# A change to a kernel

A Trainium2 kernel in raw Bass. Each change is traced through the code before it is run; then its result is given, and at the end why.

## The inputs

From the reference program:

~~~python
D_MODEL = 1024
BATCH = 1
SEQ = 256
DEPTH = 2
GRID_W = 64
CTX_LEN = 256
N_MIXERS = 4
DIFF_MIXER = 0
NA_MIXER = 1
GQA_MIXER = 2
CONV_MIXER = 3
HEAD_DIM = 64
ATTN_SCALE = HEAD_DIM ** -0.5
DIFF_HEADS = D_MODEL // (2 * HEAD_DIM)
NA_HEADS = D_MODEL // HEAD_DIM
NA_WR = 8
NA_WC = 16
NA_QC = 16
NA_KC = NA_QC + NA_WC
GQA_Q_HEADS = D_MODEL // HEAD_DIM
GQA_KV_HEADS = 4
GQA_GROUP = GQA_Q_HEADS // GQA_KV_HEADS
ROPE_THETA = 10000.0
Q_BLOCK = 128
CONV_WIDTH = 3
N_EXPERTS = 16
N_GROUPS = 4
GROUP_SIZE = N_EXPERTS // N_GROUPS
GROUP_SCORE_TOPK = 2
TOPK_GROUPS = 1
TOP_K = 2
EXPERT_FF = 512
NORM_EPS = 1e-6
NEG_INF = -1e30
kernel_name = 'hybrid_interleaved_diffusion_trunk_shared_router_moe'
_drawn_inputs = setup_inputs
def setup_inputs(seed: int = 0) -> dict:
    key = jax.random.key(seed)
    keys = iter(jax.random.split(key, 64))
    def nrm(shape, scale):
        return jax.random.normal(next(keys), shape, jnp.float32) * scale
    def gain(shape):
        return 1.0 + nrm(shape, 0.02)
    n_a, n_b, n_c, n_d = (len(range(m, DEPTH, N_MIXERS)) for m in range(N_MIXERS))
    d = D_MODEL
    fan = d ** -0.5
    return {
        'x': nrm((BATCH, SEQ, d), 1.0),
        'c': nrm((BATCH, d), 1.0),
        'ctx': nrm((BATCH, CTX_LEN, d), 1.0),
        'c_ctx': nrm((d,), 1.0),
        'ada_w': nrm((DEPTH, d, 6 * d), 0.5 * fan),
        'ada_b': nrm((DEPTH, 6 * d), 0.02),
        'norm1_g': gain((DEPTH, d)),
        'norm2_g': gain((DEPTH, d)),
        'final_norm_g': gain((d,)),
        'diff_w_qkv': nrm((n_a, d, 3 * d), fan),
        'diff_w_o': nrm((n_a, d, d), fan),
        'diff_lambda_q1': nrm((n_a, HEAD_DIM), 0.1),
        'diff_lambda_k1': nrm((n_a, HEAD_DIM), 0.1),
        'diff_lambda_q2': nrm((n_a, HEAD_DIM), 0.1),
        'diff_lambda_k2': nrm((n_a, HEAD_DIM), 0.1),
        'diff_subln_g': gain((n_a, 2 * HEAD_DIM)),
        'na_w_qkv': nrm((n_b, d, 3 * d), fan),
        'na_w_o': nrm((n_b, d, d), fan),
        'na_rpb': nrm((n_b, NA_HEADS, 2 * NA_WR - 1, 2 * NA_WC - 1), 0.1),
        'gqa_w_qkv': nrm((n_c, d, (GQA_Q_HEADS + 2 * GQA_KV_HEADS) * HEAD_DIM), fan),
        'gqa_w_o': nrm((n_c, GQA_Q_HEADS * HEAD_DIM, d), fan),
        'gqa_q_norm_g': gain((n_c, HEAD_DIM)),
        'gqa_k_norm_g': gain((n_c, HEAD_DIM)),
        'conv_w_in': nrm((n_d, d, 3 * d), fan),
        'conv_w': nrm((n_d, CONV_WIDTH, d), CONV_WIDTH ** -0.5),
        'conv_w_out': nrm((n_d, d, d), fan),
        'router_w': nrm((d, N_EXPERTS), fan),
        'router_bias': nrm((N_EXPERTS,), 0.01),
        'moe_w_gate': nrm((DEPTH, N_EXPERTS, d, EXPERT_FF), fan),
        'moe_w_up': nrm((DEPTH, N_EXPERTS, d, EXPERT_FF), fan),
        'moe_w_down': nrm((DEPTH, N_EXPERTS, EXPERT_FF, d), EXPERT_FF ** -0.5),
    }
def setup_inputs(seed=0):
    import zlib
    import numpy as np
    out = dict(_drawn_inputs(seed))
    spreads = {}
    factors = {'final_norm_g': 9.164, 'diff_subln_g': 3.757, 'na_rpb': 25.848}
    for name, (base, spread) in spreads.items():
        noise = np.random.default_rng([zlib.crc32(name.encode()), seed]).standard_normal(out[name].shape)
        drawn = base * np.exp(spread * noise) if base else spread * noise
        out[name] = jnp.asarray(drawn.astype(out[name].dtype))
    for name, factor in factors.items():
        out[name] = (out[name] * factor).astype(out[name].dtype)
    return out
~~~

## The kernel

This version passes the check below. Parts that the changes do not touch are left out, as marked.

~~~python
import math
from contextlib import ExitStack
import numpy as np
import concourse.bass as bass
from concourse import mybir
F32 = mybir.dt.float32
F32R = mybir.dt.float32r
I32 = mybir.dt.int32
ALU = mybir.AluOpType
ACT = mybir.ActivationFunctionType
X_AXIS = mybir.AxisListType.X
P = 128
D = 1024
KC = D // P
SEQ = 256
CTX = 256
LAYERS = 2
TILES = (SEQ + CTX) // P
CTX_TILES = CTX // P
GRID_W = 64
GRID_H = SEQ // GRID_W
HD = 64
SCALE = HD ** -0.5
EPS = 1e-6
DIFF_HEADS = D // (2 * HD)
NA_HEADS = D // HD
NA_WR, NA_WC = 8, 16
# ... lines 28 to 30 left out
N_EXP, N_GRP = 16, 4
# ... lines 32 to 36 left out
SLOTS = 32
GROUPS = P // SLOTS
MAX_BLOCKS = N_EXP + (2 * (SEQ + CTX) - N_EXP) // SLOTS
BLK_COLS = MAX_BLOCKS + 3
ROUND = 1.5 * 2.0 ** 23
SET_KB = (0, 48, 96)
H_KB, R_KB, ARENA_KB = 144, 160, 184
TILES_OF = [list(range(TILES)), list(range(CTX_TILES, TILES))]
# ... lines 45 to 54 left out
def constants():
# ... lines 56 to 73 left out
    row, col = (tok // GRID_W).astype(np.float32), (tok % GRID_W).astype(np.float32)
# ... lines 75 to 80 left out
    valid = (keys >= c0) & (keys < c0 + NA_WC)
# ... lines 82 to 84 left out
def build_trunk(nc, x, c, ctx, c_ctx, ada_w, ada_b, norm1_g, norm2_g, final_norm_g, diff_w_qkv, diff_w_o,
# ... lines 86 to 88 left out
    with ExitStack() as stack:
        def sb(name, shape, dt=F32):
            return stack.enter_context(nc.sbuf_tensor(name, shape, dt))
        def sem(name):
            return stack.enter_context(nc.semaphore(name))
# ... lines 94 to 111 left out
        ao = over("ao", SET_KB[2] + 32, [P, TILES, D])
# ... lines 113 to 117 left out
        bias = over("bias", R_KB, [P, NA_HEADS, 6, GRID_W])
# ... lines 119 to 121 left out
        resid = sb("resid", [P, TILES, D])
# ... lines 123 to 131 left out
        stat = sb("stat", [P, 4, 4 * DIFF_HEADS])
# ... lines 133 to 141 left out
        ps = stack.enter_context(nc.psum_tensor("ps", [P, 8, 512], F32))
# ... lines 143 to 145 left out
        lam_products = small_in[:, 4 * P:4 * P + 2 * HD].rearrange("p (a b) -> p a b", b=HD)
        def tm(l, t):
            if l == 0:
                return tm_all[:, t]
# ... lines 150 to 157 stand in the diff
        NORM_AT = {"1 of 0": 0, "sub": TILES, "2 of 0": TILES + 1, "1 of 1": 2 * TILES + 1, "2 of 1": 3 * TILES + 1}
        def norm_step(name):
            return NORM_AT[name] + 1
        def squares(name):
            return {"1 of 0": 1, "2 of 0": TILES + 1, "1 of 1": 3 * TILES + 1, "2 of 1": 4 * TILES + 1}[name]
        FG = FF // GROUPS
        DG = D // GROUPS
        def moe_part(at, n):
            return moe[:, at:at + n]
        rt = moe_part(0, 1024).rearrange("p (i w) -> p i w", w=TILES * N_EXP)
        oh_slot = moe_part(1024, 2 * TILES * SLOTS).rearrange("p (q s) -> p q s", s=SLOTS)
        oh_blk = moe_part(1280, 2 * TILES * BLK_COLS).rearrange("p (q s) -> p q s", s=BLK_COLS)
        ones = moe_part(2080, P)
        blk_none = moe_part(1024, DG)
        blk_in = [moe_part(2208 + b * DG, DG) for b in range(2)]
        blk_inT = moe_part(2720, DG).rearrange("p (k s) -> p k s", s=SLOTS)
        blk_silu, blk_act = moe_part(2976, FG), moe_part(3104, FG)
        blk_actT = moe_part(3232, FG).rearrange("p (k s) -> p k s", s=SLOTS)
        blk_out = [moe_part(3360 + b * DG, DG) for b in range(2)]
# ... lines 177 to 180 left out
        def const(name, n=None):
            lo, hi = CONST_AT[name]
            return cst[:, lo:hi]
        ident = const("ident")
# ... lines 185 to 191 left out
        s_bias_done = sem("bias_masked")
# ... lines 193 to 207 left out
        s_rows = sem("rows_loaded")
# ... lines 209 to 233 left out
        s_wm = [sem(f"wo_products_{l}") for l in range(LAYERS)]
        s_we = [sem(f"wo_added_{l}") for l in range(LAYERS)]
        s_h = [sem(f"h2_ready_{l}") for l in range(LAYERS)]
        s_hst = [sem(f"h2_stored_{l}") for l in range(LAYERS)]
# ... lines 238 to 245 stand in the diff
        s_rk = [sem(f"ranks_{l}") for l in range(LAYERS)]
        s_oh = [sem(f"slot_marks_{l}") for l in range(LAYERS)]
        s_tab = [sem(f"slot_table_{l}") for l in range(LAYERS)]
        s_idx = [sem(f"plan_ready_{l}") for l in range(LAYERS)]
# ... lines 250 to 257 left out
        m_ix = [sem(f"block_indices_{l}") for l in range(LAYERS)]
# ... lines 259 to 277 left out
        for l in range(LAYERS):
            groups = (range(6), (2, 3, 4, 5, 0, 1))[l]
            jobs = [(g, t) for g in groups for t in (TILES_OF[l] if g < 2 else range(TILES))]
# ... lines 281 to 288 left out
            def add_qkv(g, slot):
                last = max(n for n, (gg, _) in enumerate(jobs) if gg == g)
# ... lines 291 to 334 left out
        def split_weights(eng, l, p, half):
# ... lines 336 to 340 left out
            if eng is nc.scalar:
# ... lines 342 to 347 left out
                eng.copy(high, strip(l, st)[:, ks]).then_inc(s_whi, 1)
# ... lines 349 to 352 left out
        def split_inputs(eng, l, s, half):
            ks, cols = slice(half * KC // 2, (half + 1) * KC // 2), slice(s * CTX, s * CTX + (CTX, SEQ)[s])
            number = sum(HALF_INPUTS[:l]) + 2 * s + half
            if eng is nc.scalar:
                for copied in (s_heA, s_heD):
                    eng.wait_ge(copied[l], s * KC // 2 + (half + 1) * KC // 4)
                eng.copy(x_high[:, ks, cols], hT[:, ks, cols]).then_inc(s_xhi, 1)
# ... lines 360 to 364 left out
        def stream_in(eng, l, s):
            for half in range(2):
                j = 2 * half + (eng is nc.vector)
                eng.wait_ge(s_ht[l][s], j + 1)
                for c in range(2):
# ... lines 370 to 372 left out
                    shift, scale = mod[:, l, k, s:s + 1], mod[:, l, KC + k, s:s + 1]
                    if eng is nc.scalar:
                        eng.activation(dst, src, ACT.Identity, bias=shift, scale=scale).then_inc(s_heA[l], 1)
                    else:
                        eng.tensor_scalar(dst, src, scale, shift, ALU.mult, ALU.add).then_inc(s_heD[l], 1)
# ... lines 378 to 400 left out
        NT = [len(t) for t in TILES_OF]
        HALF = D // 2
        def scaled(l, m):
            return sum(NT[:l]) + m + 1
# ... lines 405 to 408 left out
        def _(sp):
# ... lines 410 to 428 left out
            sp.dma_start(resid[:, 0:CTX_TILES], ctx.rearrange("a (t p) d -> p (a t) d", p=P)).then_inc(s_x, 16)
            sp.dma_start(resid[:, CTX_TILES:TILES], x.rearrange("a (t p) d -> p (a t) d", p=P)).then_inc(s_x, 16)
            for j in range(2, ADA_QKV + 1):
                load_strip(0, j)
            for i, v in enumerate((diff_lambda_q1, diff_lambda_k1, diff_lambda_q2, diff_lambda_k2)):
# ... lines 434 to 436 left out
            def load_rows(l, targets):
                for i, piece, s in targets:
                    src = bass.AP(mod_dram[l], (piece * KC * 2 + s) * P, [[0, P], [2 * P, KC], [1, P]])
                    sp.dma_start(rows[:, i].rearrange("p (k n) -> p k n", n=P), src).then_inc(s_rows, 16)
# ... lines 441 to 458 left out
            def later_expert(l, e, which):
                blocks = sp.value_load(plan[0:1, bass.ds(e - 2, 1)], min_val=1, max_val=MAX_BLOCKS)
                for w, used in enumerate((m_gu, m_gu, m_dn)):
# ... lines 462 to 464 left out
            def load_experts(l):
# ... lines 466 to 468 left out
                for w, used, value in ((0, s_wm, 2 * NT[l] - 1), (1, s_wm, 2 * NT[l])):
                    sp.wait_ge(used[l], value)
                    expert_weights(l, w, 2, 2)
                if l == 0:
# ... lines 473 to 479 stand in the diff
                    for which in range(3):
                        later_expert(l, 3 * i + 3 + which, which)
                later_expert(l, N_EXP - 1, 0)
                return (sp.value_load(plan[0:1, N_EXP - 1:N_EXP], min_val=1, max_val=MAX_BLOCKS),
                        sp.value_load(plan[0:1, N_EXP + 1:], min_val=N_EXP // 2, max_val=(MAX_BLOCKS + 1) // 2))
            def load_expert_rows(l, pairs):
# ... lines 486 to 488 left out
                for m, t in enumerate(TILES_OF[l]):
# ... lines 490 to 500 left out
            for j, used in enumerate((m_gu, m_gu, m_dn)):
# ... lines 502 to 504 left out
            sp.wait_ge(s_cb[0], NT[0])
            for par in range(2):
                for h in range(NA_HEADS):
                    src = bass.AP(na_rpb.tensor, h * RPB_H * RPB_W + (NA_WR - 1 - 2 - par) * RPB_W + NA_WC - GRID_W,
                                  [[1, GRID_W], [RPB_W, 6], [1, GRID_W]])
                    sp.dma_start(bias[par * GRID_W:(par + 1) * GRID_W, h], src).then_inc(s_bias, 16)
# ... lines 511 to 519 left out
            load_rows(1, [(i, piece, 1) for i, piece in enumerate((2, 3, 4, 5))])
# ... lines 521 to 523 left out
            for m, t in enumerate(TILES_OF[1]):
                sp.wait_ge(s_fin, m + 1)
                sp.dma_start(out[0, m * P:(m + 1) * P, :], heads_out(1, t)).then_inc(s_out, 16)
            sp.wait_ge(s_out, 16 * NT[1])
        @block.gpsimd
        def _(pool):
            def in_turn():
                pool.sem_inc(s_turn, 1)
            fills = [0]
            def fill(dst, value):
                fills[0] += 1
                pool.memset(dst, value).then_inc(s_set, 1)
# ... lines 536 to 553 stand in the diff
                def gather(b, idx=None):
                    idx = gather_idx[:, b:b + 1] if idx is None else idx
                    pool.indirect_dma_start(blk_in[b], None, h_rows, bass.IndirectOffsetOnAxis(ap=idx, axis=0),
                                            bounds_check=last_row, oob_is_err=False).then_inc(m_ga[l][b], 16)
                def scatter(b, src):
# ... lines 559 to 561 left out
                pool.wait_ge(s_hst[l], 16 * NT[l])
                for b in range(2):
                    gather(b, slot_idx[:, b:b + 1])
                pool.memset(blk_none, 0.0).then_inc(m_ix[l], 1)
                pool.wait_ge(m_ix[l], 2)
                pool.tensor_copy(scatter_idx[:, 1:2], slot_idx[:, 2 * BLK_COLS - 1:2 * BLK_COLS]).then_inc(m_ix[l], 1)
                pool.tensor_copy(scatter_idx[:, 0:1], slot_idx[:, 2 * BLK_COLS - 1:2 * BLK_COLS]).then_inc(m_ix[l], 1)
                pool.wait_ge(m_ix[l], 4)
# ... lines 570 to 576 left out
                for b in range(2):
                    pool.wait_ge(m_xt[l], b + 1)
                    pool.tensor_copy(gather_idx[:, b:b + 1], slot_idx[:, b + 2:b + 3]).then_inc(m_ix[l], 1)
                    pool.wait_ge(m_ix[l], b + 5)
                    in_turn()
                    gather(b)
                with pool.Fori(1, pairs) as j:
                    for b in range(2):
                        pool.wait_ge(m_xt[l], 2 * j + b + 1)
                        in_turn()
                        pool.tensor_copy(gather_idx[:, b:b + 1], slot_idx[:, bass.ds(2 * j + b + 2, 1)]).then_inc(m_ix[l], 1)
                        pool.wait_ge(m_ix[l], 4 * j + 2 * b + 3)
# ... lines 589 to 592 left out
                        pool.tensor_copy(scatter_idx[:, b:b + 1], slot_idx[:, bass.ds(2 * j + b + BLK_COLS - 2, 1)]) \
                            .then_inc(m_ix[l], 1)
                        pool.wait_ge(m_ix[l], 4 * j + 2 * b + 4)
# ... lines 596 to 599 left out
                for b in range(2):
                    pool.wait_ge(m_sc[l][b], pairs * 16 + 16 * b)
                    in_turn()
                    pool.tensor_copy(scatter_idx[:, b:b + 1], slot_idx[:, bass.ds(2 * pairs + b + BLK_COLS - 2, 1)]) \
                        .then_inc(m_ix[l], 1)
                    pool.wait_ge(m_ix[l], 4 * pairs + b + 3)
                    in_turn()
                    pool.wait_ge(m_y[l], 2 * pairs + b)
                    in_turn()
                    scatter(b, blk_out[b])
# ... lines 610 to 621 stand in the diff
                act.activation(dst, src, ACT.Square, accum_out=stat[:, 0, t:t + 1]).then_inc(s_sq, 1)
            act.wait_ge(s_vec, 1)
            act.wait_ge(s_set, 1)
            for s in range(2):
                act.activation(cond[:, :, s], vec[:, 8 * s:8 * s + 8], ACT.Silu).then_inc(s_cond, 1)
            def copy_mod(a):
# ... lines 628 to 630 left out
                act.copy(mod_part[:], ps[:, mod_banks(a)[0]]).then_inc(s_adc, 1)
            def norm1(l, t):
                square_rows(t, resid[:, t], tm(l, t))
                act.wait_ge(s_ms, norm_step(f"1 of {l}") + t)
                act.activation(stat[:, 2, t:t + 1], stat[:, 1, t:t + 1], ACT.Sqrt).then_inc(s_rt, 1)
            def weigh_first(l, m):
                act.wait_ge(s_yl[l][m % 2], 32 * (m // 2 + 1))
                y1 = val[:, 2 * (m % 2)]
                act.activation(y1, y1, ACT.Copy, scale=wts[:, 0, m:m + 1]).then_inc(s_w1[l], 1)
# ... lines 640 to 646 left out
            for l in range(LAYERS):
# ... lines 648 to 662 left out
                def copy_turned(m, g, t):
# ... lines 664 to 666 left out
                    if g >= 2:
                        act.copy(kT[:, kk, t * P:(t + 1) * P], src).then_inc(s_qc[l], 1)
                        return
                    q_to, t0 = (qT, t) if l == 0 else (q_lat, t - CTX_TILES)
                    act.copy(q_to[:, kk, t0 * P:(t0 + 1) * P], src).then_inc(s_qc[l], 1)
                last = None
                for n, (g, t) in enumerate(qkv_jobs[l]):
# ... lines 674 to 680 left out
                    if qkv_copy[l][n][0] == "act":
# ... lines 682 to 689 left out
                        act.activation(dst, ps[:, n % 2], ACT.Copy,
                                       scale=SCALE if g < 2 else 1.0).then_inc(s_qeA[l], 1)
# ... lines 692 to 698 left out
                if l == 0:
                    def exps(u):
# ... lines 701 to 705 left out
                        for cc in range(2):
                            act.activation(hT[:, 2 * (u % 3) + cc, 0:nk], ps[:, 2 * (u % 2) + cc, 0:nk], ACT.Exp,
                                           bias=att[:, u % 3, cc:cc + 1],
                                           accum_out=att[:, u % 3, 4 + cc:5 + cc]).then_inc(s_ex[0], 1)
                    def copy_probs(u):
# ... lines 711 to 715 left out
                        act.copy(hT[:, 6 + u % 2, 0:nk], ps[:, (4, 7)[u % 2], 0:nk]).then_inc(s_pc[0], 1)
                    def copy_out(u):
                        t, h = units[0][u]
                        act.wait_ge(s_pv[0], u + 1)
                        act.activation(ps[:, 5, 2 * HD:4 * HD], ps[:, 5, 0:2 * HD], ACT.Square,
                                       accum_out=stat[:, 0, 8 * t + h:8 * t + h + 1]).then_inc(s_hs, 1)
                        act.copy(heads_out(0, t)[:, h * 2 * HD:(h + 1) * 2 * HD], ps[:, 5, 0:2 * HD]).then_inc(s_oe[0], 1)
# ... lines 723 to 733 left out
                    act.activation(stat[:, 2], stat[:, 1], ACT.Sqrt).then_inc(s_rt, 1)
                else:
                    def copy_probs1(u):
# ... lines 737 to 739 left out
                        act.copy(hT[:, 4 + u % 2], ps[:, (4, 7)[u % 2]]).then_inc(s_pc[1], 1)
                    U = len(units[1])
                    for u, (t, h) in enumerate(units[1]):
# ... lines 743 to 745 left out
                        act.activation(hT[:, u % 4], ps[:, u % 4], ACT.Exp, bias=att[:, u % 4, 0:1],
# ... lines 747 to 751 left out
                def turned_out(m):
                    t = TILES_OF[l][m]
                    if l == 0 and m == 0:
                        act.wait_ge(s_lam, 3)
                    for hf in range(2):
                        act.wait_ge(s_ot[l], 2 * m + hf + 1)
                        dst = hT[:, 4 * hf:4 * hf + 4, t * P:(t + 1) * P]
                        src = ps[:, 4 + hf].rearrange("p (k t) -> p k t", t=P)
                        if l == 0:
                            act.activation(dst, src, ACT.Copy, scale=subln[:, 0:1]).then_inc(s_oc[l], 1)
                        else:
                            act.copy(dst, src).then_inc(s_oc[l], 1)
                def square_half(m, hf):
                    t = TILES_OF[l][m]
                    act.wait_ge(s_we[l], 2 * m + hf + 1)
                    if hf == 1:
                        act.wait_ge(s_sq, squares(f"2 of {l}") + 2 * m)
                    act.activation(ps[:, 7], resid[:, t, hf * HALF:(hf + 1) * HALF], ACT.Square,
# ... lines 770 to 776 stand in the diff
                    square_half(m, 1)
# ... lines 778 to 787 stand in the diff
                turned_out(0)
                for m in range(NT[l]):
                    if m + 1 < NT[l]:
# ... lines 791 to 797 stand in the diff
                        store_h(m - 1)
# ... lines 799 to 805 stand in the diff
                def copy_block_out(b):
                    act.copy(blk_out[b], ps[:, 5, 0:DG]).then_inc(m_y[l], 1)
                gate = ps[:, 0, 0:FG]
                with act.Fori(0, pairs) as j:
                    act.activation(att[:, 0, 3:4], att[:, 0, 0:1], ACT.Silu)
# ... lines 811 to 829 left out
            for m, t in enumerate(TILES_OF[1]):
                act.wait_ge(s_cb[1], m + 1)
                act.activation(heads_out(1, t), resid[:, t], ACT.Square, accum_out=stat[:, 0, t:t + 1]).then_inc(s_sq, 1)
            act.wait_ge(s_fms, 1)
            act.activation(stat[:, 2, 0:TILES], stat[:, 1, 0:TILES], ACT.Sqrt).then_inc(s_frt, 1)
        @block.vector
        def _(dve):
            steps = [0]
            def step(ins):
                steps[0] += 1
                ins.then_inc(s_v, 1)
                dve.wait_ge(s_v, steps[0])
# ... lines 842 to 845 left out
            tt, ts, stt = dve.tensor_tensor, dve.tensor_scalar, dve.scalar_tensor_tensor
# ... lines 847 to 857 left out
            def modulation(l, first, last):
                cols = slice(first * KC, last * KC)
# ... lines 860 to 872 left out
            def norm1(l, t):
# ... lines 874 to 877 left out
                ts(tm(l, t), resid[:, t], stat[:, 3, t:t + 1], None, ALU.mult).then_inc(s_xn[l], 1)
            def add_experts(l, m):
                t = TILES_OF[l][m]
                if l == 0:
                    dve.wait_ge(s_rows, 16 * 8)
# ... lines 883 to 887 left out
            def router_weights(l):
                dve.wait_ge(s_ada, 2 * ADA)
                for s in range(l, 2):
                    shift, scale = (mod[:, l, piece * KC:(piece + 1) * KC, s].unsqueeze(2).to_broadcast([P, KC, N_EXP]) for piece in (3, 4))
# ... lines 892 to 895 left out
            for l in range(LAYERS):
# ... lines 897 to 921 left out
                for n, (g, t) in enumerate(qkv_jobs[l]):
# ... lines 923 to 946 left out
                    scale = SCALE if g < 2 else 1.0
# ... lines 948 to 952 left out
                    step(tt(dst[:, 0::2], by_cos[:, 0::2], by_sin[:, 1::2], ALU.subtract))
                    sync(tt(dst[:, 1::2], by_cos[:, 1::2], by_sin[:, 0::2], ALU.add), s_qeD[l])
                if l == 0:
# ... lines 956 to 964 left out
                    def probs(u):
# ... lines 966 to 971 left out
                        step(ts(p1, p1, a[:, 7:8], lam[:, 5:6], ALU.mult, ALU.mult))
                        stt(p0, p0, a[:, 6:7], p1, ALU.mult, ALU.add).then_inc(s_pr, 1)
# ... lines 974 to 989 left out
                    sync(mean_square(stat[:, 1], stat[:, 0], 2 * HD), s_ms)
                    dve.wait_ge(s_rt, norm_step("sub"))
                    step(dve.reciprocal(stat[:, 3], stat[:, 2]))
                    def normalise_heads(m):
                        o = heads_out(0, m).rearrange("p (h d) -> p h d", d=2 * HD)
                        r = stat[:, 3, 8 * m:8 * m + 8].unsqueeze(2).to_broadcast([P, DIFF_HEADS, 2 * HD])
# ... lines 996 to 1002 stand in the diff
                        step(dve.reciprocal(att[:, u % 4, 3:4], att[:, u % 4, 2:3]))
                        dve.wait_ge(s_pv[1], u + 1)
                        ts(heads_out(1, t)[:, h * HD:(h + 1) * HD], ps[:, 5 + u % 2, 0:HD], att[:, u % 4, 3:4], None,
                           ALU.mult).then_inc(s_oe[1], 1)
                    for u, (t, h) in enumerate(units[1]):
# ... lines 1008 to 1011 left out
                        step(tt(loc, loc, bias[:, h, lo:lo + GRID_H].rearrange("p r c -> p (r c)"), ALU.add))
# ... lines 1013 to 1022 left out
                if l == 0:
                    dve.wait_ge(s_rows, 16 * 6)
                else:
                    dve.wait_ge(s_rows, 16 * (8 + 4))
                def add_out(m, hf):
                    t = TILES_OF[l][m]
                    j = 2 * m + hf
                    cols = slice(hf * HALF, (hf + 1) * HALF)
# ... lines 1031 to 1036 stand in the diff
                    step(mean_square(stat[:, 1, t:t + 1], stat[:, 0, t:t + 1], D))
                    dve.wait_ge(s_sq, squares(f"2 of {l}") + 2 * m + 1)
# ... lines 1039 to 1044 stand in the diff
                        ALU.mult, ALU.add).then_inc(s_lgs, 1)
                dve.wait_ge(s_lg[l], 1)
                step(dve.tensor_copy(logit_shift[:, l:2], ps[:, 6, (TILES + l) * N_EXP:(TILES + 2) * N_EXP]
                                     .rearrange("p (s e) -> p s e", e=N_EXP)))
                for m in range(NT[l]):
# ... lines 1050 to 1053 left out
                finish_row(NT[l] - 1)
                nt = NT[l]
# ... lines 1056 to 1058 left out
                dve.wait_ge(s_lg[l], nt + 1)
# ... lines 1060 to 1063 left out
                rb = rbias[:].unsqueeze(1).to_broadcast([P, nt, N_EXP])
                step(tt(r3(2), r3(1), rb, ALU.add))
                sel = r3(2, nt * N_GRP, GRP)
                sums = rt[:, 3:5, :].rearrange("p i w -> p (i w)")[:, 0:nt * N_GRP * 6].rearrange("p (a b) -> p a b", b=6)
                step(tt(sums[:, :, 0:2], sel[:, :, 0:2], sel[:, :, 2:4], ALU.add))
                step(tt(sums[:, :, 2:4], sel[:, :, 0:4:2], sel[:, :, 1:4:2], ALU.add))
                step(tt(sums[:, :, 4:5], sel[:, :, 0:1], sel[:, :, 3:4], ALU.add))
                step(tt(sums[:, :, 5:6], sel[:, :, 1:2], sel[:, :, 2:3], ALU.add))
                g5, g6, g7 = rt[:, 5, 0:nt * N_GRP], rt[:, 6, 0:nt * N_GRP], rt[:, 7, 0:nt * N_GRP]
                step(dve.tensor_reduce(g5, sums, X_AXIS, ALU.max))
                def first_best(dst, src, rev, a, b, tmp):
                    mx = rt[:, 15, 0:a]
                    step(dve.tensor_reduce(mx, src, X_AXIS, ALU.max))
                    step(tt(tmp, src, mx.unsqueeze(2).to_broadcast([P, a, b]), ALU.is_equal))
                    step(tt(tmp, tmp, rev.unsqueeze(1).to_broadcast([P, a, b]), ALU.mult))
                    step(dve.tensor_reduce(mx, tmp, X_AXIS, ALU.max))
                    step(tt(dst, tmp, mx.unsqueeze(2).to_broadcast([P, a, b]), ALU.is_equal))
                first_best(r3(6, nt, N_GRP), r3(5, nt, N_GRP), const("rev_group"), nt, N_GRP, r3(7, nt, N_GRP))
                step(ts(g7, g6, NEG, -NEG, ALU.mult, ALU.add))
                s4 = r3(3, nt * N_GRP, GRP)
                step(tt(s4, sel, g7.unsqueeze(2).to_broadcast([P, nt * N_GRP, GRP]), ALU.add))
                first_best(r3(8), r3(3), const("rev_expert"), nt, N_EXP, r3(4))
                step(stt(rt[:, 3, 0:w], rt[:, 8, 0:w], -3.0 * NEG, rt[:, 3, 0:w], ALU.mult, ALU.add))
                first_best(r3(9), r3(3), const("rev_expert"), nt, N_EXP, r3(4))
                sync(tt(rt[:, 10, 0:w], rt[:, 8, 0:w], rt[:, 9, 0:w], ALU.add), s_ch[l])
# ... lines 1089 to 1117 left out
                tt(oh_slot[:, 0:Q], slot, rt[:, 13, 0:Q].unsqueeze(2).to_broadcast([P, Q, SLOTS]), ALU.is_equal).then_inc(s_oh[l], 1)
# ... lines 1119 to 1122 left out
                tt(here, here, dest.unsqueeze(3).to_broadcast([P, 2, nt, BLK_COLS]), ALU.mult).then_inc(s_oh[l], 1)
# ... lines 1124 to 1146 left out
                with dve.Fori(0, pairs) as j:
                    for b in range(2):
# ... lines 1149 to 1153 left out
                        tt(blk_act, up, blk_silu, ALU.mult).then_inc(m_ac[l], 1)
# ... lines 1155 to 1165 left out
            dve.wait_ge(s_sq, squares("2 of 1") + 3 * NT[1] - 1)
# ... lines 1167 to 1170 left out
            for m, t in enumerate(TILES_OF[1]):
                stt(heads_out(1, t), resid[:, t], stat[:, 3, t:t + 1], rows[:, 4], ALU.mult, ALU.mult).then_inc(s_fin, 1)
        @block.tensor
        def _(pe):
# ... lines 1175 to 1184 left out
            def mod_products(a):
# ... lines 1186 to 1191 left out
                for k in range(KC):
                    q = 32 * (k % 4)
                    mm = pe.matmul(ps[q:q + 32, mod_banks(a)[0], :], cond[:, k, :], strip(0, at[0]["ada", a])[:, k, :],
                                   start=(k < 4), stop=(k >= 4), skip_group_check=True)
                mm.then_inc(s_ada, 1)
            def mod_turn(a):
                pe.wait_ge(s_adc, a + 1)
                for k in range(4):
                    mm = turn(ps[:, mod_banks(a)[1], k * P:(k + 1) * P], mod_part[:, k * P:(k + 1) * P])
                mm.then_inc(s_adt, 1)
# ... lines 1202 to 1207 left out
            for l in range(LAYERS):
                def turn_stream(s):
# ... lines 1210 to 1215 left out
                    for j, bank in enumerate(STREAM_BANKS[s]):
                        for c in range(2):
                            for t in range(2):
                                mm = turn(ps[:, bank, (2 * c + t) * P:(2 * c + t + 1) * P],
                                          tm(l, 2 * s + t)[:, (2 * j + c) * P:(2 * j + c + 1) * P])
                        mm.then_inc(s_ht[l][s], 1)
                def turn_qk(n):
# ... lines 1223 to 1228 left out
                    for k in range(4):
                        mm = (turn_mirrored if mirrored else turn)(ps[:, 4 + m % 2, k * P:(k + 1) * P],
                                  tm(l, 0)[:, (m % 2) * STRIP + k * P:(m % 2) * STRIP + (k + 1) * P])
                    mm.then_inc(s_qt[l], 1)
                for n, (g, t) in enumerate(qkv_jobs[l]):
# ... lines 1234 to 1246 left out
                    for k in range(KC):
# ... lines 1248 to 1256 left out
                        for i, (x_part, w_part) in enumerate(((x_high, high), (x_high, low), (x_low, high))):
                            mm = pe.matmul(ps[:, n % 2], x_part[:, k, tok], w_part, start=(k == 0 and i == 0),
                                           stop=(k == KC - 1 and i == 2))
                        if k == KC // 2 - 1 and is_last:
                            mm.then_inc(s_half, 1)
                    mm.then_inc(s_qm[l], 1)
# ... lines 1263 to 1280 left out
                if l == 0:
                    def scores(u):
# ... lines 1283 to 1286 left out
                        for cc in range(2):
                            dims = slice(cc * HD, (cc + 1) * HD)
                            mm = pe.matmul(ps[:, 2 * (u % 2) + cc, 0:nk], qT[dims, h, t * P:(t + 1) * P],
                                           kT[dims, h, 0:nk], start=True, stop=True)
                        mm.then_inc(s_sc[0], 1)
                    def turn_probs(u):
# ... lines 1293 to 1296 left out
                        for k in range(key_tiles(t)):
                            mm = turn(ps[:, (4, 7)[u % 2], k * P:(k + 1) * P], hT[:, 2 * (u % 3), k * P:(k + 1) * P])
                        mm.then_inc(s_pt[0], 1)
                    def attend(u):
# ... lines 1301 to 1305 left out
                        for k in range(nk):
                            mm = pe.matmul(ps[:, 5, 0:2 * HD], hT[:, 6 + u % 2, k * P:(k + 1) * P],
                                           val[:, k, h * 2 * HD:(h + 1) * 2 * HD], start=(k == 0), stop=(k == nk - 1))
                        mm.then_inc(s_pv[0], 1)
# ... lines 1310 to 1324 left out
                else:
# ... lines 1326 to 1333 left out
                    def turn_probs1(u):
# ... lines 1335 to 1337 left out
                        for k in range(TILES):
                            mm = turn(ps[:, (4, 7)[u % 2], k * P:(k + 1) * P], hT[:, u % 4, k * P:(k + 1) * P])
                        mm.then_inc(s_pt[1], 1)
                    def attend1(u):
# ... lines 1342 to 1345 left out
                        for k in range(TILES):
                            mm = pe.matmul(ps[:, 5 + u % 2, 0:HD], hT[:, 4 + u % 2, k * P:(k + 1) * P],
                                           val[:, k, h * HD:(h + 1) * HD], start=(k == 0), stop=(k == TILES - 1))
                        mm.then_inc(s_pv[1], 1)
# ... lines 1350 to 1357 left out
                def turn_out(m):
                    t = TILES_OF[l][m]
# ... lines 1360 to 1363 left out
                    for hf in range(2):
                        if m >= 1:
                            pe.wait_ge(s_oc[l], 2 * (m - 1) + hf + 1)
                        for k in range(4):
                            mm = (turn_mirrored if l == 1 else turn)(
                                ps[:, 4 + hf, k * P:(k + 1) * P], heads_out(l, t)[:, (4 * hf + k) * P:(4 * hf + k + 1) * P])
                        mm.then_inc(s_ot[l], 1)
                def project_out(m):
                    t = TILES_OF[l][m]
                    for hf in range(2):
                        j = 2 * m + hf
                        if j >= 2:
                            pe.wait_ge(s_we[l], j - 1)
                        if m == 0:
                            wait_strip(pe, l, at[l]["wo", hf])
                        for k in range(KC):
                            if hf == 0 and k % (KC // 2) == 0:
                                pe.wait_ge(s_oc[l], 2 * m + k // (KC // 2) + 1)
                            mm = pe.matmul(ps[:, j % 2], hT[:, k, t * P:(t + 1) * P], strip(l, at[l]["wo", hf])[:, k, :],
                                           start=(k == 0), stop=(k == KC - 1))
                            if k == KC - 1:
                                mm.then_inc(s_wm[l], 1)
                            if hf == 0 and m >= 1 and k == 1:
                                turn_row(m - 1, 1)
                            if hf == 0 and m >= 1 and k == KC - 2:
                                logits(m - 1, 1)
                            if hf == 1 and k == KC // 2:
                                turn_row(m, 0)
                def turn_row(m, hf):
                    t = TILES_OF[l][m]
                    pe.wait_ge(s_we[l], 2 * m + hf + 1)
                    if m >= 1:
                        pe.wait_ge(s_h2A[l], 2 * (m - 1) + hf + 1)
                    for k in range(4):
                        mm = turn(ps[:, 2 + hf, k * P:(k + 1) * P], resid[:, t, (4 * hf + k) * P:(4 * hf + k + 1) * P])
                    mm.then_inc(s_h2t[l], 1)
                def logits(m, hf):
# ... lines 1401 to 1407 stand in the diff
                turn_out(0)
                if l == 0:
                    pe.wait_ge(s_late, 16 * LATE_LOADS)
                    pe.wait_ge(s_modR, 2)
                pe.wait_ge(s_mod, 4 + l)
                one = const("block")[:, 1:2].to_broadcast([P, P])
                for s in range(l, 2):
                    mm = pe.matmul(ps[:, 6, (TILES + s) * N_EXP:(TILES + s + 1) * N_EXP], one, logit_shift[:, s], start=True, stop=True)
                mm.then_inc(s_lg[l], 1)
                for m in range(NT[l]):
                    if m + 1 < NT[l]:
# ... lines 1419 to 1421 left out
                turn_row(NT[l] - 1, 1)
                logits(NT[l] - 1, 1)
                pe.wait_ge(s_set, l + 2)
                pe.wait_ge(s_oc[l], 2 * NT[l])
                pe.wait_ge(s_ch[l], 1)
                nt = NT[l]
                w = nt * N_EXP
                both = rt[:, 10:12, :].rearrange("p i w -> p (i w)")
                pe.matmul(ps[:, 4, 0:w + N_EXP], const("before"), both[:, 0:w + N_EXP], start=True, stop=False)
                for j in range(nt):
                    later = both[:, j * N_EXP:(j + 1) * N_EXP].unsqueeze(1).to_broadcast([P, nt - j, N_EXP])
                    mm = pe.matmul(ps[:, 4, (j + 1) * N_EXP:w + N_EXP].rearrange("p (a b) -> p a b", b=N_EXP), ones, later,
                                   start=False, stop=(j == nt - 1))
                mm.then_inc(s_rk[l], 1)
                pe.wait_ge(s_oh[l], 2)
                for q in range(2 * nt):
                    for g in range(GROUPS):
                        mm = pe.matmul(ps[g * SLOTS:(g + 1) * SLOTS, 4, P:P + BLK_COLS], oh_slot[:, q], oh_blk[:, q],
                                       start=(q == 0), stop=(q == 2 * nt - 1), skip_group_check=True)
                mm.then_inc(s_tab[l], 1)
                def block_products(bank, n_out, lhs_T, n_chunks, weights):
                    for k in range(n_chunks):
                        for g in range(GROUPS):
                            mm = pe.matmul(ps[g * SLOTS:(g + 1) * SLOTS, bank, 0:n_out], lhs_T[:, k, :], weights(k, g),
                                           start=(k == 0), stop=(k == n_chunks - 1), skip_group_check=True)
                    return mm
# ... lines 1448 to 1451 left out
                def downs(i, which):
# ... lines 1453 to 1455 left out
                    block_products(5, DG, blk_actT, FF // P, lambda k, g: down[:, k, g * DG:(g + 1) * DG]).then_inc(m_dn[l], 1)
# ... lines 1457 to 1511 left out
~~~

## The check

Each version is built for the chip and then run in the instruction-level simulator with its race detector on. The run must end, and the outputs must be finite and agree with the reference within bounds. A version can fail by a data race, a semaphore race, a deadlock, NaN or inf, wrong values, a read of memory that it has not written, or a refusal by the build. The simulator fills memory that was never written with NaN and refuses most reads of bytes that still belong to an earlier tile.

## Change 1, to the kernel above

~~~diff
--- before.py
+++ after.py
@@ -150,8 +150,8 @@
             return tm_ctx[:, t] if t < CTX_TILES else tm_lat[:, t - CTX_TILES]
         def heads_out(l, t):
             return ao[:, t - TILES_OF[l][0]]
-        def turned_rows(l, t):
-            return heads_out(l, t).rearrange("p (k t) -> p k t", t=P)
+        def turned_row(l, m):
+            return ao[:, (m + 1) % TILES if l == 0 else 2 + m].rearrange("p (k t) -> p k t", t=P)
         def row(l, piece, t):
             s = int(t >= CTX_TILES)
             return rows[:, 2 * (piece % 3) + s if l == 0 else piece]
@@ -238,8 +238,6 @@
         s_h2t = [sem(f"h2_turned_{l}") for l in range(LAYERS)]
         s_h2A = [sem(f"h2_turned_copied_act_{l}") for l in range(LAYERS)]
         s_lg = [sem(f"logits_{l}") for l in range(LAYERS)]
-        s_xs = sem("h2_scaled")
-        s_pl = sem("pool_steps")
         s_lgs = sem("logits_scaled")
         s_le = [sem(f"logit_exps_{l}") for l in range(LAYERS)]
         s_ch = [sem(f"choices_{l}") for l in range(LAYERS)]
@@ -473,7 +471,7 @@
                     sp.wait_ge(s_we[0], 2 * NT[0])
                     load_rows(0, [(s, 5, s) for s in range(2)])
                 sp.wait_ge(s_hst[l], 16 * NT[l])
-                sp.wait_ge(s_h2t[l], 2 * NT[l])
+                sp.wait_ge(s_lg[l], NT[l] + 1)
                 expert_weights(l, 2, 2, 2)
                 sp.wait_ge(s_idx[l], 2)
                 with sp.Fori(0, (N_EXP - 4) // 3) as i:
@@ -536,18 +534,10 @@
                 pool.wait_ge(s_set, fills[0])
             fill(cond[:], 0.0)
             for l in range(LAYERS):
-                pool.wait_ge(s_rows, 16 * (6, 12)[l])
-                for m, t in enumerate(TILES_OF[l]):
-                    h2 = heads_out(l, t)
-                    pool.wait_ge(s_xs, scaled(l, m))
-                    pool.tensor_tensor(h2, h2, row(l, 2, t), ALU.mult).then_inc(s_pl, 1)
-                    pool.wait_ge(s_pl, scaled(l, m))
-                    pool.tensor_tensor(h2, h2, row(l, 1, t), ALU.add).then_inc(s_h[l], 1)
-                    if m == NT[l] - 2:
-                        pool.wait_ge(s_lg[l], NT[l] + 1)
-                        fill(ones, 1.0)
-                        pool.memset(moe_part(2208, 2 * DG), 0.0).then_inc(m_ix[l], 1)
-                        pool.wait_ge(m_ix[l], 1)
+                pool.wait_ge(s_lg[l], NT[l] + 1)
+                fill(ones, 1.0)
+                pool.memset(moe_part(2208, 2 * DG), 0.0).then_inc(m_ix[l], 1)
+                pool.wait_ge(m_ix[l], 1)
                 h_rows = h_dram[l][0:NT[l] * P].rearrange("n (g f) -> (n g) f", g=GROUPS)
                 made = y_dram[l].rearrange("n (g f) -> (n g) f", g=GROUPS)
                 last_row, last_made = pool.to_reg(GROUPS * NT[l] * P - 1), pool.to_reg(GROUPS * 2 * TILES * P - 1)
@@ -610,12 +600,13 @@
                 if l == 0:
                     pool.wait_ge(s_small, 16 * VECTOR_LOADS)
                     pool.wait_ge(s_bias, 16 * 2 * NA_HEADS)
-                    table = bias[:].rearrange("p h r c -> p (h r) c")
-                    valid = const("valid").unsqueeze(1).to_broadcast([P, NA_HEADS * 6, GRID_W])
-                    invalid = const("invalid").unsqueeze(1).to_broadcast([P, NA_HEADS * 6, GRID_W])
-                    pool.tensor_tensor(table, table, valid, ALU.mult).then_inc(s_bias_done, 1)
-                    pool.wait_ge(s_bias_done, 1)
-                    pool.tensor_tensor(table, table, invalid, ALU.add).then_inc(s_bias_done, 1)
+                    valid = const("valid").unsqueeze(1).to_broadcast([P, 6, GRID_W])
+                    invalid = const("invalid").unsqueeze(1).to_broadcast([P, 6, GRID_W])
+                    for h in range(NA_HEADS):
+                        pool.tensor_tensor(bias[:, h], bias[:, h], valid, ALU.mult).then_inc(s_bias_done, 1)
+                    for h in range(NA_HEADS):
+                        pool.wait_ge(s_bias_done, NA_HEADS)
+                        pool.tensor_tensor(bias[:, h], bias[:, h], invalid, ALU.add).then_inc(s_bias_done, 1)
         @block.scalar
         def _(act):
             def square_rows(t, src, dst):
@@ -770,7 +761,9 @@
                                    accum_out=stat[:, 0, 8 * hf + t:8 * hf + t + 1]).then_inc(s_sq, 1)
                 def copy_turned_row(m, hf):
                     act.wait_ge(s_h2t[l], 2 * m + hf + 1)
-                    act.copy(turned_rows(l, TILES_OF[l][m])[:, 4 * hf:4 * hf + 4],
+                    if l == 0 and m == NT[0] - 1 and hf == 0:
+                        act.wait_ge(s_hst[0], 16 * (NT[0] - 2))
+                    act.copy(turned_row(l, m)[:, 4 * hf:4 * hf + 4],
                              ps[:, 2 + hf].rearrange("p (k t) -> p k t", t=P)).then_inc(s_h2A[l], 1)
                 def finish_row(m):
                     t = TILES_OF[l][m]
@@ -778,10 +771,6 @@
                     copy_turned_row(m, 1)
                     act.wait_ge(s_ms, norm_step(f"2 of {l}") + m)
                     act.activation(stat[:, 2, t:t + 1], stat[:, 1, t:t + 1], ACT.Sqrt).then_inc(s_rt, 1)
-                def scale_row(m):
-                    t = TILES_OF[l][m]
-                    act.wait_ge(s_lgs, scaled(l, m))
-                    act.activation(heads_out(l, t), resid[:, t], ACT.Copy, scale=stat[:, 3, t:t + 1]).then_inc(s_xs, 1)
                 def store_h(m):
                     act.wait_ge(s_h[l], m + 1)
                     act.dma_start(h_dram[l][m * P:(m + 1) * P, :], heads_out(l, TILES_OF[l][m])).then_inc(s_hst[l], 16)
@@ -791,7 +780,6 @@
                         turned_out(m + 1)
                     if m >= 1:
                         finish_row(m - 1)
-                        scale_row(m - 1)
                     square_half(m, 0)
                     copy_turned_row(m, 0)
                     if m >= 1:
@@ -799,7 +787,6 @@
                 finish_row(NT[l] - 1)
                 act.wait_ge(s_lgs, scaled(l, NT[l] - 1))
                 act.activation(rt[:, 0, 0:NT[l] * N_EXP], logit_rows[:, 0:NT[l] * N_EXP], ACT.Exp, scale=-1.0).then_inc(s_le[l], 1)
-                scale_row(NT[l] - 1)
                 store_h(NT[l] - 1)
                 act.wait_ge(s_idx[l], 2)
                 pairs = act.value_load(plan[0:1, N_EXP + 1:], min_val=N_EXP // 2, max_val=(MAX_BLOCKS + 1) // 2)
@@ -996,7 +983,7 @@
                         tt(o, o, r, ALU.mult).then_inc(s_on, 1)
                     normalise_heads(0)
                 else:
-                    dve.wait_ge(s_bias_done, 2)
+                    dve.wait_ge(s_bias_done, 2 * NA_HEADS)
                     def scale_out(u):
                         t, h = units[1][u]
                         dve.wait_ge(s_ex[1], u + 1)
@@ -1031,6 +1018,7 @@
                     dve.wait_ge(s_wm[l], j + 1)
                     step(tt(ps[:, j % 2], ps[:, j % 2], row(l, 0, t)[:, cols], ALU.mult))
                     sync(tt(resid[:, t, cols], resid[:, t, cols], ps[:, j % 2], ALU.add), s_we[l])
+                    step(tt(heads_out(l, t)[:, cols], resid[:, t, cols], row(l, 2, t)[:, cols], ALU.mult))
                 def finish_row(m):
                     t = TILES_OF[l][m]
                     dve.wait_ge(s_sq, squares(f"2 of {l}") + 2 * m)
@@ -1039,6 +1027,7 @@
                     sync(stt(stat[:, 1, t:t + 1], stat[:, 0, 8 + t:9 + t], 1.0 / D, stat[:, 1, t:t + 1], ALU.mult, ALU.add), s_ms)
                     dve.wait_ge(s_rt, norm_step(f"2 of {l}") + m)
                     step(dve.reciprocal(stat[:, 3, t:t + 1], stat[:, 2, t:t + 1]))
+                    stt(heads_out(l, t), heads_out(l, t), stat[:, 3, t:t + 1], row(l, 1, t), ALU.mult, ALU.add).then_inc(s_h[l], 1)
                     dve.wait_ge(s_lg[l], m + 2)
                     cols = slice(m * N_EXP, (m + 1) * N_EXP)
                     stt(logit_rows[:, cols], ps[:, 6, cols], stat[:, 3, t:t + 1], logit_shift[:, int(t >= CTX_TILES)],
@@ -1401,7 +1390,7 @@
                     t = TILES_OF[l][m]
                     pe.wait_ge(s_h2A[l], 2 * m + hf + 1)
                     for k in range(4 * hf, 4 * hf + 4):
-                        mm = pe.matmul(ps[:, 6, m * N_EXP:(m + 1) * N_EXP], turned_rows(l, t)[:, k, :],
+                        mm = pe.matmul(ps[:, 6, m * N_EXP:(m + 1) * N_EXP], turned_row(l, m)[:, k, :],
                                        router_w2[:, int(t >= CTX_TILES), k, :], start=(k == 0), stop=(k == KC - 1))
                     if hf == 1:
                         mm.then_inc(s_lg[l], 1)
~~~

### Trace

1. The hunks, in order.
- `turned_rows(l, t)` becomes `turned_row(l, m)`: layer 0 uses `ao[:, (m + 1) % 4]`, layer 1 uses `ao[:, 2 + m]`.
- Semaphores `s_xs` and `s_pl` are dropped.
- SP waits `s_lg[l] >= NT + 1` instead of `s_h2t[l] >= 2*NT` before `expert_weights(l, 2, 2, 2)`.
- Pool loses the h2 multiply and add; its wait on `s_lg`, `fill(ones)` and memset remain.
- The bias masking is split into 16 multiplies and 16 adds; `s_bias_done` ends at 32.
- ACT `copy_turned_row` writes `turned_row` and gains a wait on `s_hst[0]` for m = 3, hf = 0.
- ACT `scale_row` and its three uses go.
- DVE waits `s_bias_done >= 32`.
- DVE `add_out` gains resid × row 2 into `heads_out`.
- DVE `finish_row` gains an in-place `stt` that increments `s_h`.
- PE `logits` reads `turned_row`.

2. Slot map. Layer 0: h2 of tile m is `ao[:, m]`; turned rows 0, 1, 2, 3 are in slots 1, 2, 3, 0. Layer 1: h2 is in slots 0 and 1, turned rows in 2 and 3. `ao` has four slots, so every index is legal.

3. Does turned row 0 destroy the attention heads of tile 1 in slot 1? ACT calls `turned_out(1)` before `copy_turned_row(0, 0)`, and that waits for `s_ot` 3 and 4, which the transposes reading slot 1 increment. Middle trip: `turned_out(3)` comes before the copy of row 2 into slot 3. The reads finish first.

4. Does `add_out(m, 0)` overwrite turned row m-1 in slot m while PE reads it? For m = 1, `logits(0, 1)` is issued at `k == KC - 2` of the first half of `project_out(1)`, and the k = 7 matmul increments `s_wm` to 3. DVE waits `s_wm >= j + 1` = 3. The Trainium skill (TensorE) says matmuls start and complete in program order, so that logit read is complete. The call `logits(m, 0)` is in omitted lines, but its two halves form one accumulation, start at k = 0 and stop at k = 7, so half 0 precedes half 1. The same numbers hold for m = 3: `s_wm` 7 follows `logits(2, 1)`.

5. Row 3 goes into slot 0, which held h2 of tile 0. At that copy ACT has issued `store_h(0)` in trip 1 and `store_h(1)` in trip 2; `store_h(2)` follows the copy. The wait is `16 * (4 - 2)` = 32, the full count of both issued stores, so no later DMA can fill it. Half 1 follows on the same engine. `store_h(1)` needs `s_h` 2 from DVE `finish_row(1)`, whose `s_rt` comes from ACT `finish_row(1)` one trip earlier. No cycle closes here.

6. Layer 1, slots 2 and 3: printed heads are in slots 0 and 1 only. The writes come after `s_h2t`, hence after attention on PE. The arena overlays are partly left out; the printed alias is set 2's third weight block, at `SET_KB[2] + 32`. SP loads it after `s_hst` full and `s_lg` NT + 1, which is one for the shift matmul and one per row. That covers the last read of every turned row and every stored h2.

7. DVE arithmetic. Old: (resid·r)·row2 + row1. New: (resid·row2)·r + row1, the same up to rounding. `add_out` reads resid just written under `sync(..., s_we[l])`; the body of `sync` is omitted, so whether it waits cannot be read. Its twin `step` waits, and existing pairs such as writing `rt[:, 10]` with `sync` show only its increment. The new product uses `step`, so the later `stt` sees it; `stat[:, 3]` is also stepped. All operands are SBUF fp32, and the in-place `stt` names identical elements. `row(l, 2)` and `row(l, 1)` are loaded: DVE waits `s_rows` 96 and 192 before `add_out`. The reload `load_rows(0, [(s, 5, s)...])` touches rows 0 and 1 only, while the new reads use 2 to 5.

8. `s_h` gets one increment per row, DVE alone, and `store_h(m)` waits m + 1. The `stt` precedes the `s_lg` wait in `finish_row`, so it adds no dependency on PE logits.

9. Bias: 16 multiplies, each on its own head, then a wait for 16 before the first add. The adds increment only after that, so value 16 means all multiplies. Later waits in the loop hold already. Each Pool core's read-after-write is covered by that wait. DVE's 32 means every add. Shapes `[P, 6, GRID_W]` match `bias[:, h]`.

10. Pool fills: cond 1, ones 2 and 3, and PE waits `l + 2`. The memset still takes `m_ix` to 1 and `blk_none` to 2. The removed `s_rows` wait served only the removed reads.

11. What else did `scale_row` order? It waited `s_lgs`, incremented by the DVE read of bank 6: `stt(logit_rows[:, cols], ps[:, 6, cols], ...)`. Through ACT it came before `copy_turned_row(m, 0)`, whose `s_h2A` releases `logits(m, 0)` into the same bank 6. The Trainium skill (PSUM) makes such an overlap a collision even on disjoint columns. `logits` itself waits only on `s_h2A`.

12. Does another path remain? `turn_row(m, 0)` waits `s_we >= 2m + 1`, and its copy precedes `logits(m, 0)`. That increment comes from DVE `add_out(m, 0)`. If DVE runs `finish_row(m - 1)` before `add_out(m, 0)`, the bank 6 read lies ahead of it in the strict FIFO, and the stepped `tt` of `add_out` lies between them. For m = 1: read of row 0, then `s_we` 3, then transpose, copy, `logits(1, 0)`. If `finish_row(m - 1)` came after `add_out(m, 0)`, nothing printed would order the pair.

13. The four lines of the DVE loop that settle this are left out. Printed neighbours favour the first order: ACT runs `finish_row(m - 1)` before `square_half(m, 0)`, and PE places `logits(m - 1, 1)` just ahead of the `s_wm` that releases `add_out(m, 0)`. This is support, not proof.

14. Remaining waits: the final Exp keeps its own `s_lgs` wait, and `scaled` counts every row. ACT's `Sqrt` keeps `s_ms`. Banks 2 and 3 keep `s_h2A` in `turn_row`.

15. No certain fault appears. The riskiest new access among the buffers is `add_out` writing slot m over turned row m-1, closed by `dve.wait_ge(s_wm[l], j + 1)`. The chief remaining risk is the bank 6 overlap of steps 11 to 13, which would be a data race. The forecast is a pass, with moderate confidence.

Verdict before the run: it passes the check (chance of passing: 64 in 100).

### Result

The version passed the check. It also gave the right result on a Trainium2 chip.

## Why change 1 passed

A near version failed with a semaphore race:

~~~text
SemaphoreRace: Activation (I-1537) waits for semaphore $178 h2_stored_0 >= 16, which can be met by Activation (I-1508) (incremented it to 16) and also by Activation (I-1525) (incremented it to 32): on hardware the wait may pass after either.
~~~

From that version to this one:

~~~diff
--- before.py
+++ after.py
@@ -763,5 +763,5 @@
                     act.wait_ge(s_h2t[l], 2 * m + hf + 1)
                     if l == 0 and m == NT[0] - 1 and hf == 0:
-                        act.wait_ge(s_hst[0], 16)
+                        act.wait_ge(s_hst[0], 16 * (NT[0] - 2))
                     act.copy(turned_row(l, m)[:, 4 * hf:4 * hf + 4],
                              ps[:, 2 + hf].rearrange("p (k t) -> p k t", t=P)).then_inc(s_h2A[l], 1)
~~~

In layer 0, `turned_row` puts the turned copy of row 3 in `ao[:, (m + 1) % TILES]`, which is slot 0. `store_h(0)` is a DMA reading h2 of tile 0 from that slot. ACT must not overwrite the slot until that read is over, and issuing the DMA earlier on the same queue does not establish that.

The line that keeps it right is `act.wait_ge(s_hst[0], 16 * (NT[0] - 2))`, with NT[0] = 4, so 32. Before that wait ACT has issued exactly `store_h(0)` and `store_h(1)`; `store_h(2)` is issued after the first half-copy of row 3. The value 32 is therefore the full count of every store issued so far.

The near version waited for 16. Its message names I-1537 waiting on `h2_stored_0 >= 16`, met by I-1508 or by I-1525; from the code these are likely `store_h(0)` and `store_h(1)`. The Trainium skill (DMA) gives the rule: two DMAs in flight that share a semaphore can fill a partial count together, so 16 does not prove that the first has finished. The chip result of the near version is not run.

The trace in hindsight. The forecast was right. Step 5 decided it: two issued stores, 16 × 2 = 32, and "no later DMA can fill it", which is exactly what the near version's message turns on. Step 1 miscounted: the diff removes two calls of `scale_row`, `scale_row(m - 1)` and `scale_row(NT[l] - 1)`, besides its definition, not three uses. Step 5's "one trip earlier" holds only when counted from the copy of row 3, since ACT `finish_row(1)` is in the same trip as `store_h(1)`. Neither touches the verdict.

Steps 4, 7, 12 and 13 leaned on left-out lines: the call `logits(m, 0)`, the body of `sync`, and the order of the vector loop. Step 13 called its own support "not proof". The pass shows that the simulator found no bank 6 conflict between the logit read and the next row's matmul, and no stale read of `resid`; the chip run gave the right result. Neither prints the order of the loop, so step 12's account of it stays likely.

To carry over. When a buffer is reused while several DMAs increment one semaphore, count the DMAs issued before the wait on every path: the wait must ask for their full sum, unless the increments it leaves out are ordered after those it counts, since otherwise a smaller multiple of 16 can be reached by parts of several.
